# A change to a kernel

A Trainium2 kernel in Tile. Each change is traced through the code before it is run; then its result is given, and at the end why.

## The inputs

From the reference program:

~~~python
D_MODEL = 1024
BATCH = 1
SEQ = 512
DEPTH = 1
SSM_WIDTH = D_MODEL
SSM_GROUP = 16
SSM_GROUPS = SSM_WIDTH // SSM_GROUP
SSM_STATE = 64
SSM_CHUNK = 128
DT_MIN = 1e-3
DT_MAX = 1e-1
HEAD_DIM = 64
HEADS_PER_GROUP = D_MODEL // 128
DILATED_GROUPS = ((128, 1), (512, 4), (2048, 16))
N_DIL = len(DILATED_GROUPS)
ATTN_WIDTH = HEADS_PER_GROUP * HEAD_DIM
QKV_WIDTH = N_DIL * ATTN_WIDTH
ROPE_DIM = HEAD_DIM // 4
ROPE_THETA = 500000.0
Q_BLOCK = 128
NEG_INF = -1e30
EPS = 1e-6
SPLITS = (SSM_WIDTH, SSM_WIDTH, QKV_WIDTH, QKV_WIDTH, QKV_WIDTH, ATTN_WIDTH, D_MODEL, D_MODEL)
IN_WIDTH = sum(SPLITS)
kernel_name = "hybrid_s5_dilated_attn_gated_block"
~~~

The reference program's inputs, by name, type and shape:

~~~text
x: float32 [1, 512, 1024]
positions: int32 [1, 512]
norm_w: float32 [1, 1024]
w_in: float32 [1, 1024, 9216]
lam_re: float32 [1, 64, 64]
lam_im: float32 [1, 64, 64]
log_dt: float32 [1, 64]
b_re: float32 [1, 64, 64, 16]
b_im: float32 [1, 64, 64, 16]
c_re: float32 [1, 64, 16, 64]
c_im: float32 [1, 64, 16, 64]
d_skip: float32 [1, 1024]
w_glu: float32 [1, 1024, 1024]
q_norm_w: float32 [1, 3, 64]
k_norm_w: float32 [1, 3, 64]
w_ssm_out: float32 [1, 1024, 1024]
w_attn_out: float32 [1, 512, 1024]
w_o: float32 [1, 1024, 1024]
~~~

## The kernel

This version passes the check below. Parts that the changes do not touch are left out, as marked.

~~~python
import math
from contextlib import ExitStack
import numpy as np
import concourse.bass as bass
import concourse.tile as tile
from concourse import mybir
from concourse.masks import make_identity
from concourse._compat import with_exitstack
F32 = mybir.dt.float32
F32R = mybir.dt.float32r
I32 = mybir.dt.int32
AF = mybir.ActivationFunctionType
ALU = mybir.AluOpType
AX = mybir.AxisListType
PSUM = bass.MemoryType.PSUM
DRAM = bass.MemoryType.DRAM
P = 128
D = 1024
S = 512
KT = D // P
NB = S // P
G = 64
N = 64
Q = 16
T = 8
C = S // T
NJ = 8
NI = C // NJ
HD = 64
NP = 4
NG = 3
U0, ZS0, Q0, K0, V0, ZA0, RS0, RA0 = 0, 1024, 2048, 3584, 5120, 6656, 7168, 8192
EPS = 1e-6
BIG = 1e30
MAGIC = 12582912.0
# ... lines 36 to 38 left out
GELU_C = 0.7978845608028654
# ... lines 40 to 43 left out
PI_LO = float(np.nextafter(np.float32(math.pi), np.float32(0)))
INV_FREQ = [float(np.float32(np.float64(500000.0) ** np.float64(np.float32(-2.0 * i / 16.0)))) for i in range(8)]
@with_exitstack
def tile_hybrid_block(ctx: ExitStack, tc: tile.TileContext, x, positions, norm_w, w_in, lam_re, lam_im,
# ... lines 48 to 50 left out
    pe, act, dve, pool, sp = nc.tensor, nc.scalar, nc.vector, nc.gpsimd, nc.sync
    dbg = dbg or {}
    cst = ctx.enter_context(tc.tile_pool(name="cst", bufs=1))
    wp = ctx.enter_context(tc.tile_pool(name="wp", bufs=3))
    big = ctx.enter_context(tc.tile_pool(name="big", bufs=1))
    tmp = ctx.enter_context(tc.tile_pool(name="tmp", bufs=6))
    sml = ctx.enter_context(tc.tile_pool(name="sml", bufs=2))
    dram = ctx.enter_context(tc.tile_pool(name="dram", bufs=1, space=DRAM))
    ps_first = ExitStack()
    ps_p = ps_first.enter_context(tc.tile_pool(name="ps_p", bufs=3, space=PSUM))
    ps_g = ps_first.enter_context(tc.tile_pool(name="ps_g", bufs=5, space=PSUM))
    scr_t = big.tile([P, 4096], F32, name="scr", tag="s4")
    scr_o = [0]
    def scr(shape, dtype=F32):
        n = int(np.prod(shape[1:]))
        o = scr_o[0]
        scr_o[0] += n
        assert scr_o[0] <= 4096
        v = scr_t[0:shape[0], o:o + n]
        if len(shape) == 3:
            v = v.rearrange("p (a b) -> p a b", b=shape[2])
        elif len(shape) == 4:
            v = v.rearrange("p (a b c) -> p a b c", b=shape[2], c=shape[3])
        return v if dtype == F32 else v.bitcast(dtype)
    def bank(name):
        return ps_g.tile([P, 512], F32, name=name, tag="g")
    def t2k(name, dtype=F32):
        return tmp.tile([P, 512], dtype, name=name, tag="t2k")
    def split(hi, lo, src, scale=1.0, lo_eng=None):
        e = lo_eng or dve
        act.activation(hi, src, AF.Copy, scale=scale)
        if scale == 1.0:
            e.tensor_tensor(lo, src, hi.bitcast(F32), op=ALU.subtract)
        else:
            e.scalar_tensor_tensor(lo, src, scale, hi.bitcast(F32), op0=ALU.mult, op1=ALU.subtract)
    def rsqrt(y, v, shape, ta, tb, iters=3):
        dve.tensor_scalar(ta.bitcast(I32), v.bitcast(I32), 1, None, op0=ALU.logical_shift_right)
        dve.tensor_scalar(y.bitcast(I32), ta.bitcast(I32), -1.0, float(0x5F3759DF), op0=ALU.mult, op1=ALU.add)
        for _ in range(iters):
            dve.tensor_tensor(ta, y, y, op=ALU.mult)
            dve.scalar_tensor_tensor(tb, ta, -0.5, v, op0=ALU.mult, op1=ALU.mult)
            dve.scalar_tensor_tensor(y, tb, 1.5, y, op0=ALU.add, op1=ALU.mult)
    def mm3(o, lh, ll, rh, rl, first, last):
        pe.matmul(o, lh, rh, start=first, stop=False, skip_group_check=True)
        pe.matmul(o, lh, rl, start=False, stop=False, skip_group_check=True)
        pe.matmul(o, ll, rh, start=False, stop=last, skip_group_check=True)
# ... lines 97 to 99 left out
    def section(w, k0, k1, *cols):
        return [w[0][k0 * P:k1 * P, c:c + n] for c, n in cols]
    def cm_spec(w, c0, kts=KT):
        return (section(w, 0, kts, (c0, P)), kts, P)
    def tok_spec(w, *cols):
        return [(section(w, 4 * h, 4 * h + 4, *cols), 4, 256) for h in range(2)]
    def wide_spec(w, *cols):
        return [(section(w, 2 * h, 2 * h + 2, *cols), 2, 512) for h in range(4)]
# ... lines 108 to 120 left out
    def head(base, g, hp):
        return (base + g * 512 + hp * P, P)
# ... lines 123 to 137 left out
    def prefetch(n):
        while len(loaded) < min(n, len(plan)):
            loaded.append(load_w(*plan[len(loaded)]))
    def get_w():
        i = taken[0]
        taken[0] += 1
        prefetch(i + 1 + look)
        return loaded[i]
    def load_w(srcs, kts, cols):
        raw = wp.tile([P, kts, cols], F32, name="w_raw", tag="w_raw", bufs=2)
        w = cols // len(srcs)
        for i, s in enumerate(srcs):
            sp.dma_start(raw[:, :, i * w:(i + 1) * w], s.rearrange("(k p) c -> p k c", p=P))
        hi = wp.tile([P, kts, cols], F32R, name="w_hi", tag="w_hi")
        lo = wp.tile([P, kts, cols], F32R, name="w_lo", tag="w_lo")
        split(hi, lo, raw, lo_eng=lo_w[0])
        return hi, lo
    def cm_unit(rh, rl, kts=KT):
        hi, lo = get_w()
        ps = ps_p.tile([P, 512], F32, name="pj", tag="pj")
        for k in range(kts):
            mm3(ps, hi[:, k], lo[:, k], rh[:, k], rl[:, k], k == 0, k == kts - 1)
        return ps
    ident = cst.tile([P, P], F32, name="ident")
    make_identity(nc, ident)
    nw8 = big.tile([KT, P], F32, name="nw8", tag="s7a")
    act.dma_start(nw8, norm_w[0].rearrange("(k p) -> k p", p=P))
    nwc = cst.tile([P, KT], F32, name="nwc")
# ... lines 166 to 168 left out
    x_all = big.tile([P, NB, D], F32, name="x_all", tag="s3")
# ... lines 170 to 177 left out
    hT_hi = cst.tile([P, KT, S], F32R, name="hT_hi")
    hT_lo = cst.tile([P, KT, S], F32R, name="hT_lo")
# ... lines 180 to 184 left out
    junk = big.tile([P, D], F32, name="junk", tag="s6a")
# ... lines 186 to 209 left out
    if "hT" in dbg:
        sp.dma_start(dbg["hT"], hT_hi.bitcast(F32).rearrange("p k s -> p (k s)"))
    ud = dram.tile([8, Q, 8, T, C], F32, name="ud")
    Xs = big.tile([P, 2, NI, G // 2 * NJ], F32, name="Xs", tag="s2")
    Xsv = Xs.rearrange("p a i (g j) -> p a g j i", j=NJ)
    def load_u(j, Uj=None):
        if Uj is None:
            Uj = t2k("Uj")
        sp.dma_start(Uj, ud[j].rearrange("q g s c -> s q g c"))
        return Uj.rearrange("p (g c) -> p g c", g=8)
    def coef(dst, j, a1, a2, n0, n1, t, eng):
        n, ng = n1 - n0, dst.shape[1]
        sh = [P, ng, n, Q]
        gs = slice(ng * j, ng * j + ng)
        ar = AT[:, 0, gs, n0:n1].unsqueeze(3).broadcast_to(sh)
        ai = AT[:, 1, gs, n0:n1].unsqueeze(3).broadcast_to(sh)
        tv = t[:, 0:ng * n * Q].rearrange("p (g k q) -> p g k q", g=ng, k=n)
        dve.tensor_tensor(dst, a1.unsqueeze(2).broadcast_to(sh), ar, op=ALU.mult)
        eng.tensor_tensor(tv, a2.unsqueeze(2).broadcast_to(sh), ai, op=ALU.mult)
        dve.tensor_tensor(dst, dst, tv, op=ALU.add)
    def u_unit(j, ps=None):
        if ps is None:
            ps = cm_unit(hT_hi, hT_lo)
        uT = t2k("uT")
        act.copy(uT.rearrange("p (h r c) -> p r c h", h=2, r=4), ps.rearrange("p (r c h) -> p r c h", r=4, h=2))
        sp.dma_start(ud[j].rearrange("q g s c -> g q (s c)"), uT)
    def w_unit(j):
        ba = ab[j % 2][:, 0:8 * T * Q].rearrange("p (g k q) -> p g k q", g=8, k=T)
        g8 = slice(8 * j, 8 * j + 8)
        coef(ba, j, BB[:, g8], BB2[:, g8], 1, T + 1, ab[2], pool)
        W = big.tile([P, 8, P], F32, name="W", tag=("s6a", "s6b")[j % 2])
        for h in range(2):
            ps = bank("wps")
            for g in range(4):
                pe.transpose(ps[:, g * P:(g + 1) * P], ba[:, 4 * h + g].rearrange("p k q -> p (k q)"), ident)
            act.copy(W[:, 4 * h:4 * h + 4].rearrange("p g n -> p (g n)"), ps)
        return W
    def x_unit(j, W):
        Uj = load_u(j)
        ps = bank("xps")
        pv = ps.rearrange("p (a g c) -> p a g c", a=2, g=4)
        for g in range(8):
            for a in range(2):
                h = g % 2
                pe.matmul(pv[64 * h:64 * h + 64, a, g // 2, :], W[:, g, 64 * a:64 * a + 64], Uj[:, g, :],
                          start=True, stop=True, skip_group_check=True)
        for a in range(2):
            act.copy(Xsv[:, a, 4 * j:4 * j + 4], pv[:, a].rearrange("p g (j i) -> p g j i", j=NJ))
    first = [(get_w(), ps_p.tile([P, 512], F32, name="pj", tag="pj")) for _ in range(3)]
    for h in range(2):
        for (hi, lo), ps in first:
# ... lines 261 to 270 left out
    sp.dma_start(dt, log_dt.rearrange("o g -> g o"))
    def exp_exact(dst, src, shape, pfx):
        k = scr(shape)
        r = scr(shape)
# ... lines 275 to 288 left out
        dve.scalar_tensor_tensor(dst, dst, 1.0, m, op0=ALU.add, op1=ALU.mult)
        dve.tensor_tensor(dst, dst, pw2.bitcast(F32), op=ALU.mult)
# ... lines 291 to 300 left out
        act.activation(cs, r, AF.Sin, scale=0.5)
# ... lines 302 to 313 left out
    pw = big.tile([G, 2, 9, N], F32, name="pw", tag="s7a")
# ... lines 315 to 333 left out
    tq = big.tile([G, 2, 4, N], F32, name="tq", tag="s7b")
    for n in (1, 2, 4):
# ... lines 336 to 340 left out
        dve.tensor_tensor(tq[:, :, 0:n], a, bi_, op=ALU.mult)
        dve.tensor_tensor(o[:, 0], o[:, 0], tq[:, 1, 0:n], op=ALU.subtract)
        dve.tensor_tensor(o[:, 1], o[:, 1], tq[:, 0, 0:n], op=ALU.add)
    AT = cst.tile([P, 2, G, 9], F32, name="AT")
    fT = cst.tile([P, 2, G], F32, name="fT")
    pool.memset(AT[:, 0, :, 8:9], 1.0)
    pool.memset(AT[:, 1, :, 8:9], 0.0)
    for i in range(2):
        ps = bank("atp")
        for k in range(8):
            for h in range(2):
                pe.matmul(ps[64 * h:64 * h + 64, (7 - k) * G:(8 - k) * G], pw[:, i, k], ident[:G, :G], start=True, stop=True,
                          skip_group_check=True)
        act.copy(AT[:, i, :, 0:8], ps.rearrange("p (k g) -> p g k", k=8))
    ps = bank("ftp")
    for i in range(2):
        for h in range(2):
            pe.matmul(ps[64 * h:64 * h + 64, i * G:(i + 1) * G], pw[:, i, 8], ident[:G, :G], start=True, stop=True,
                      skip_group_check=True)
    act.copy(fT.rearrange("p a g -> p (a g)"), ps[:, 0:2 * G])
    A4 = cst.tile([P, 2, 2, G // 2], F32, name="A4")
    ATv = AT.rearrange("p a (g two) k -> p a two g k", two=2)
    for h in range(2):
        sl = slice(64 * h, 64 * h + 64)
        for i in range(2):
            pool.tensor_copy(A4[sl, i, i], ATv[sl, 0, h, :, 0])
        pool.tensor_copy(A4[sl, 1, 0], ATv[sl, 1, h, :, 0])
        pool.tensor_scalar(A4[sl, 0, 1], ATv[sl, 1, h, :, 0], -1.0, None, op0=ALU.mult)
    dd = big.tile([P, 4, G, Q], F32, name="dd", tag="s1")
    D1, D2, BB, BB2 = (dd[:, i] for i in range(4))
    bv = [b_re[0].rearrange("g n q -> n g q"), b_im[0].rearrange("g n q -> n g q")]
    sp.dma_start(D1[0:64], bv[0])
    sp.dma_start(D1[64:128], bv[1])
    sp.dma_start(D2[0:64], bv[1])
    sp.dma_start(D2[64:128], bv[0])
    pool.tensor_scalar(D2[0:64], D2[0:64], -1.0, None, op0=ALU.mult)
    nca = 8 * 9 * Q
    abt = big.tile([P, 4096], F32, name="ab", tag="s5")
    ab = [abt[:, i * nca:(i + 1) * nca] for i in range(3)]
    fr = fT[:, 0, :].unsqueeze(2).broadcast_to([P, G, Q])
    fi = fT[:, 1, :].unsqueeze(2).broadcast_to([P, G, Q])
    tbs = [t[:, 0:G * Q].rearrange("p (g q) -> p g q", g=G) for t in ab]
    pool.tensor_tensor(tbs[0], D2, fi, op=ALU.mult)
    dve.tensor_tensor(BB, D1, fr, op=ALU.mult)
    dve.tensor_tensor(BB, BB, tbs[0], op=ALU.add)
    pool.tensor_tensor(tbs[1], D1, fi, op=ALU.mult)
    dve.tensor_tensor(BB2, D2, fr, op=ALU.mult)
    dve.tensor_tensor(BB2, BB2, tbs[1], op=ALU.subtract)
    sgn = cst.tile([P, 1], F32, name="sgn")
    pool.memset(sgn[0:64], 1.0)
    pool.memset(sgn[64:128], -1.0)
    Ws = {}
    def wx(*js):
        for j in js:
            if j < 8:
                Ws[j] = w_unit(j)
            if j > 0:
                x_unit(j - 1, Ws.pop(j - 1))
# ... lines 399 to 401 left out
    sza = cst.tile([P, NP, S], F32, name="sza")
    gd = dram.tile([2, KT, P, S], F32, name="gd")
    def silu2(dst, ps):
        th = t2k("th")
        act.activation(th, ps, AF.Tanh, scale=0.5)
        dve.scalar_tensor_tensor(dst, th, 1.0, ps, op0=ALU.add, op1=ALU.mult)
    def za_unit(c):
        ps = cm_unit(hT_hi, hT_lo)
        silu2(sza[:, c], ps)
    def zs_unit(c):
        ps = cm_unit(hT_hi, hT_lo)
        z = t2k("z")
        silu2(z, ps)
        sp.dma_start(gd[0, c], z)
    def rs_unit(c):
        ps = cm_unit(hT_hi, hT_lo)
        th = t2k("th")
        act.activation(th, ps, AF.Tanh, scale=0.5)
        sp.dma_start(gd[1, c], th)
    rad = dram.tile([KT, P, S], F32, name="rad")
    def ra_unit(c):
        ps = cm_unit(hT_hi, hT_lo)
        th = t2k("th")
        act.activation(th, ps, AF.Tanh, scale=0.5)
        sp.dma_start(rad[c], th)
# ... lines 427 to 441 left out
    maskA = cst.tile([P, 2, P], F32, name="maskA")
    dve.tensor_scalar(maskA[:, 0], colt, rowt, BIG, op0=ALU.is_lt, op1=ALU.mult)
    dve.tensor_scalar(maskA[:, 1], colt, rowt, BIG, op0=ALU.is_gt, op1=ALU.mult)
    maskB = cst.tile([P, 2, P], F32, name="maskB")
# ... lines 446 to 462 left out
    wcol = cst.tile([P, NG, 2], F32, name="wcol")
    wps = bank("wcp")
    for g in range(NG):
        for a in range(2):
            wd = sml.tile([1, 2, HD], F32, name="wd", bufs=2)
# ... lines 468 to 473 left out
    tC = cst.tile([P, NG, NB, 2, 16], F32, name="tC")
    tS = cst.tile([P, NG, NB, 2, 16], F32, name="tS")
# ... lines 476 to 484 left out
    def tok_granule():
        pss = [ps_p.tile([P, 512], F32, name="pj", tag="pj") for _ in range(2)]
# ... lines 487 to 497 left out
    def v0_unit(hp, V):
        ps = cm_unit(hT_hi, hT_lo)
        vt = t2k("vt")
        act.copy(vt.rearrange("p (b r j) -> p r b j", r=4, b=4), ps.rearrange("p (r b j) -> p r b j", r=4, b=4))
        def finish():
            pt = bank("vtp")
            for b in range(NB):
                pe.transpose(pt[:, b * P:(b + 1) * P], vt[:, b * P:(b + 1) * P], ident)
            act.copy(V[:, 0].rearrange("p b c -> p (b c)"), pt)
        return finish
    def v_granule(hp, V):
        pss = tok_granule()
        for b in range(2):
            act.copy(V[:, 1:3, 2 * b:2 * b + 2], pss[b].rearrange("p (r g c) -> p g r c", r=2, g=2))
    def new_v():
        return big.tile([P, NG, NB, P], F32, name="V", tag="s6a")
    scn = big.tile([P, 4096], F32, name="scn", tag="s3")
    A4x = scn[:, 0:1024].rearrange("p (o a m) -> p o a m", o=2, a=2)
    tas = [scn[:, 1024 * i:1024 * i + 1024].rearrange("p (o a m) -> p o a m", o=2, a=2) for i in (1, 2)]
    E = scn[:, 3072:3584].rearrange("p (a m) -> p a m", a=2)
# ... lines 518 to 520 left out
    H = G // 2
# ... lines 522 to 535 left out
    def step(dst, prev, x):
        ta = tas[n_ta[0] % 2]
        n_ta[0] += 1
        dve.tensor_tensor(ta, prev.unsqueeze(1).broadcast_to([P, 2, 2, H * NJ]), A4x, op=ALU.mult)
        dve.tensor_tensor(dst, x, ta[:, :, 0], op=ALU.add)
        dve.tensor_tensor(dst, dst, ta[:, :, 1], op=ALU.add)
    Ev = E.rearrange("p a (g j) -> p a g j", j=NJ)
    def run_end(i):
        step(E, Xs[:, :, 0] if i == 1 else E, Xs[:, :, i])
    def run_carry(j):
        t = tas[0][:, :, :, 0:H]
        dve.tensor_tensor(t, Ev[:, :, :, j - 1].unsqueeze(1).broadcast_to([P, 2, 2, H]), A64, op=ALU.mult)
        cur = Ev[:, :, :, j]
        for i in range(2):
            dve.tensor_tensor(cur, cur, t[:, :, i], op=ALU.add)
    def run_first():
        ta = tas[1]
        dve.tensor_tensor(ta, E.unsqueeze(1).broadcast_to([P, 2, 2, H * NJ]), A4x, op=ALU.mult)
        tv = ta.rearrange("p o a (g j) -> p o a g j", j=NJ)
        xv_ = Xs[:, :, 0].rearrange("p a (g j) -> p a g j", j=NJ)
        for i in range(2):
            dve.tensor_tensor(xv_[:, :, :, 1:NJ], xv_[:, :, :, 1:NJ], tv[:, :, i, :, 0:NJ - 1], op=ALU.add)
    scan_work = [scan_tables]
    scan_work += [lambda i=i: run_end(i) for i in range(1, NI)]
    scan_work += [lambda j=j: run_carry(j) for j in range(1, NJ)]
    scan_work += [run_first]
    scan_work += [lambda i=i: step(Xs[:, :, i], Xs[:, :, i - 1], Xs[:, :, i]) for i in range(1, NI)]
    V = None
    fill = list(order)
    def filler():
        nonlocal V
        kind, c = fill.pop(0)
        if kind == "v0":
            V = new_v()
            v0_unit(0, V)()
        elif kind == "v":
            v_granule(0, V)
        else:
            {"za": za_unit, "zs": zs_unit, "rs": rs_unit, "ra": ra_unit}[kind](c)
# ... lines 575 to 577 left out
    gT_hi = big.tile([P, KT, S], F32R, name="gT_hi", tag="s3")
    gT_lo = big.tile([P, KT, S], F32R, name="gT_lo", tag="s4")
    Mb = [t.rearrange("p g q -> p (g q)").rearrange("p (g k) -> p g k", g=8) for t in (D1, D2, BB2)]
    for t in (D1, D2, BB2):
        pool.memset(t, 0.0)
    def ca_unit(j):
        cn = sml.tile([P, 2, P], F32, name="cn")
        rows = slice(j * P, (j + 1) * P)
        sp.dma_start(cn[:, 0, 0:64], c_re[0].rearrange("g p n -> (g p) n")[rows])
        sp.dma_start(cn[:, 0, 64:128], c_im[0].rearrange("g p n -> (g p) n")[rows])
        pool.tensor_copy(cn[:, 1, 0:64], cn[:, 0, 64:128])
        pool.tensor_copy(cn[:, 1, 64:128], cn[:, 0, 0:64])
        ps = bank("cps")
        for i in range(2):
            pe.transpose(ps[:, i * P:(i + 1) * P], cn[:, i], ident)
        p12 = sml.tile([P, 2, 8, Q], F32, name="p12")
        p12f = p12.rearrange("p a g q -> p a (g q)")
        dve.tensor_scalar(p12f[:, 0], ps[:, 0:P], sgn, None, op0=ALU.mult)
        act.activation(p12f[:, 1], ps[:, P:2 * P], AF.Copy, scale=-1.0)
        ca = ab[j % 3].rearrange("p (g k q) -> p g k q", g=8, k=9)
        for h in range(2):
            coef(ca[:, 4 * h:4 * h + 4], 2 * j + h, p12[:, 0, 4 * h:4 * h + 4], p12[:, 1, 4 * h:4 * h + 4], 0, 9,
                 abt[:, 3 * nca:], dve)
        dg = sml.tile([Q, 8, Q], F32, name="dg")
        sp.dma_start(dg.rearrange("q g p -> q (g p)"), d_skip[0:1, rows].to_broadcast([Q, P]))
        pool.tensor_tensor(dg, dg, ident[0:Q, 0:Q].unsqueeze(1).broadcast_to([Q, 8, Q]), op=ALU.mult)
        return ca, dg
    def m_unit(j, ca, dg):
        kt = big.tile([Q, 8, T, Q], F32, name="kt", tag=("s7a", "s7b")[j % 2])
        ps = bank("kps")
        for gg in range(8):
            a, b = gg % 4, gg // 4
            pe.matmul(ps[32 * a:32 * a + Q, b * P:(b + 1) * P], BB[:, 8 * j + gg, :], ca[:, gg, 1:9, :],
                      start=True, stop=True, skip_group_check=True, tile_position=(0, 32 * a))
        kv = kt.rearrange("q (b a) k p -> q a b (k p)", a=4)
        for a in range(4):
            act.copy(kv[:, a], ps[32 * a:32 * a + Q, 0:2 * P].rearrange("q (b m) -> q b m", b=2))
        pool.tensor_tensor(kt[:, :, T - 1, :], kt[:, :, T - 1, :], dg, op=ALU.add)
        M = Mb[j % 3]
        for t in range(T):
            pool.dma_start(M[Q * t:Q * t + Q, :, 0:P - Q * t], kt[:, :, t:].rearrange("q g k p -> q g (k p)"))
        return M
    def s_unit(j):
        o = 1024 + 8 * (C + 1) * (j % 2)
        Ss = uss[:, o:o + 8 * (C + 1)].rearrange("p (g c) -> p g c", g=8)
        pool.memset(Ss[:, :, 0:1], 0.0)
        Sv = Ss.rearrange("p (g two) c -> p two g c", two=2)
        for h in range(2):
            for a in range(2):
                act.copy(Sv[64 * a:64 * a + 64, h, :, 1:C + 1].rearrange("p g (j i) -> p g j i", j=NJ),
                         Xsv[64 * h:64 * h + 64, a, 4 * j:4 * j + 4])
        return Ss[:, :, 0:C]
    def y_unit(j, ca, M, Uj, Ss):
        ysb = t2k("ysb").rearrange("c (t m) -> c t m", t=4)
        ps = bank("yps")
        for g in range(8):
            o = [ps[64 - 64 * h:128 - 64 * h, g * C:(g + 1) * C] for h in range(2)]
            for h in range(2):
                pe.matmul(o[h], Uj[:, g, :], M[:, g, 64 * h:64 * h + 64], start=True, stop=False, skip_group_check=True)
            for h in range(2):
                pe.matmul(o[h], Ss[:, g, :], ca[:, g, 4 * h:4 * h + 4, :], start=False, stop=True,
                          skip_group_check=True)
        act.copy(ysb.rearrange("c t (g q) -> c g t q", q=Q), ps.rearrange("c (g t q) -> c g t q", g=8, t=4))
        return ysb
    def g_unit(j, ysb):
        yT = bank("yT")
        for r in range(NB):
            pe.transpose(yT[:, r * P:(r + 1) * P], ysb[:, NB - 1 - r], ident)
        yv = yT.rearrange("p (r h c) -> p r c h", h=2, r=4)
        s = t2k("gs")
        sv = s.rearrange("p (r c h) -> p r c h", r=4, h=2)
        act.copy(sv, yv)
        q = t2k("gq")
        act.activation(q, s, AF.Square, scale=math.sqrt(0.044715))
        dve.scalar_tensor_tensor(q, q, 1.0, s, op0=ALU.add, op1=ALU.mult)
        act.activation(q, q, AF.Tanh, scale=GELU_C)
        dve.scalar_tensor_tensor(q, q, 1.0, s, op0=ALU.add, op1=ALU.mult)
        split(gT_hi[:, j], gT_lo[:, j], q, scale=0.5)
    cas, dgs, Ms, Us, Ss_, ysbs = {}, {}, {}, {}, {}, {}
    for j in range(3):
        cas[j], dgs[j] = ca_unit(j)
# ... lines 659 to 665 left out
    uss = big.tile([P, 2 * 512 + 2 * 8 * (C + 1)], F32, name="uss", tag="s6b")
    for j in range(2):
        Us[j] = load_u(j, uss[:, 512 * (j % 2):512 * (j % 2) + 512])
    Ss_[0] = s_unit(0)
    for j in range(8):
# ... lines 671 to 673 left out
        ysbs[j] = y_unit(j, cas.pop(j), Ms.pop(j), Us.pop(j), Ss_.pop(j))
        if j + 3 < 8:
            cas[j + 3], dgs[j + 3] = ca_unit(j + 3)
        if j + 2 < 8:
            Us[j + 2] = load_u(j + 2, uss[:, 512 * (j % 2):512 * (j % 2) + 512])
        if j + 1 < 8:
            Ss_[j + 1] = s_unit(j + 1)
# ... lines 681 to 689 left out
    def wide_granule(th, tl, mid=None):
        pss = [ps_p.tile([P, 512], F32, name="pj", tag="pj") for _ in range(NB)]
        for kq in range(4):
            if mid:
                mid(kq)
            hi, lo = get_w()
            for r in range(NB):
                for k in range(2):
                    kk = 2 * kq + k
                    mm3(pss[r], th[:, kk, r * P:(r + 1) * P], tl[:, kk, r * P:(r + 1) * P], hi[:, k], lo[:, k],
                        kk == 0, kk == KT - 1)
        return pss
    def new_raw(i):
        return big.tile([P, NB, 256], F32, name="qraw", tag=("s7a", "s7b")[i])
    def qk_norm(gs, raws, sq):
        n = 4 * len(gs)
        v = sml.tile([P, 32], F32, name="qv", bufs=1)[:, 0:NB * n]
        rstd = sml.tile([P, 32], F32, name="qrstd", bufs=1)[:, 0:NB * n]
        qa = sml.tile([P, 32], F32, name="qa", bufs=1)[:, 0:NB * n]
        qb = sml.tile([P, 32], F32, name="qb", bufs=1)[:, 0:NB * n]
# ... lines 710 to 712 left out
        for i, (g, raw) in enumerate(zip(gs, raws)):
            rv = raw.rearrange("p r (h d) -> p r h d", h=4)
            dve.tensor_tensor(rv, rv, rs[:, :, 4 * i:4 * i + 4].unsqueeze(3).broadcast_to([P, NB, 4, HD]), op=ALU.mult)
            t1 = sml.tile([P, NB * 2, 2, 16], F32, name="rt1", bufs=1)
            t2 = sml.tile([P, NB * 2, 2, 16], F32, name="rt2", bufs=1)
# ... lines 718 to 742 left out
    def squares(sq, src):
        n = src.shape[1]
        s = t2k("qsq")
        act.activation(s[:, 0:n], src, AF.Square)
        sv = s[:, 0:n]
        sv = sv.rearrange("p (h d) -> p h d", d=HD) if len(sq.shape) == 2 else sv.rearrange("p (r h d) -> p r h d", r=2, d=HD)
        dve.tensor_reduce(sq, sv, AX.X, ALU.add)
    def qk_first(mid=None):
        pss = wide_granule(hT_hi, hT_lo, mid)
        raws = [new_raw(0), new_raw(1)]
        sq = sml.tile([P, NB, 8], F32, name="ssq")
        for r in range(NB):
            for i in range(2):
                act.copy(raws[i][:, r], pss[r][:, 256 * i:256 * i + 256])
            squares(sq[:, r], pss[r])
        qk_norm((0, 1), raws, sq)
        return raws
    def qk_second(hp, mid=None):
        pss = wide_granule(hT_hi, hT_lo, mid)
        raw = new_raw(0)
        V = new_v()
        sq = sml.tile([P, NB, 8], F32, name="ssq")[:, :, 0:4]
        for r in range(NB):
            act.copy(raw[:, r], pss[r][:, 0:256])
            squares(sq[:, r], pss[r][:, 0:256])
            act.copy(V[:, 1:3, r], pss[r][:, 256:512].rearrange("p (g c) -> p g c", g=2))
        qk_norm((2,), [raw], sq)
        return raw, V
    def qk_third(mid):
        pss = tok_granule()
        mid()
        raw = new_raw(0)
        sq = sml.tile([P, NB, 8], F32, name="ssq")[:, :, 0:4]
        for b in range(2):
            act.copy(raw[:, 2 * b:2 * b + 2].rearrange("p r c -> p (r c)"), pss[b])
            squares(sq[:, 2 * b:2 * b + 2], pss[b])
        qk_norm((2,), [raw], sq)
        return raw
    def scores(hp, QT, KA, KB):
        Pt = big.tile([P, 2, 2, NB, 256], F32, name="Pt", tag="s3")
        st = sml.tile([P, 2, 2, 2, NB], F32, name="st")
        def soft(h, kind, b, src):
            n0 = P if kind == 0 and b == 0 else 0
            o = Pt[:, h, kind, b, n0:256]
            nm = st[:, kind, 0, h, b:b + 1]
            dve.tensor_tensor_reduce(o, src[:, n0:256], (maskA_f, maskB_f)[kind][:, n0:256], 1.0, 3.0e38,
                                     ALU.add, ALU.min, nm)
            act.activation(o, o, AF.Exp, bias=nm, scale=-1.0, accum_out=st[:, kind, 1, h, b:b + 1])
# ... lines 791 to 814 left out
        sw = sml.tile([P, 2, 2, NB], F32, name="sw")
# ... lines 816 to 818 left out
        d = sml.tile([P, 2, 2, NB], F32, name="sd")
        nm = sml.tile([P, 2, NB], F32, name="snm")
        f = sml.tile([P, 2, 2, NB], F32, name="sf")
        lt = sml.tile([P, 2, NB], F32, name="slt")
# ... lines 823 to 830 left out
        dve.tensor_tensor(d, d, lt.unsqueeze(1).broadcast_to([P, 2, 2, NB]), op=ALU.mult)
        fb = sml.tile([P, 2, NB], F32, name="sfb")
# ... lines 833 to 843 left out
    def values(hp, Pt, V):
        ot = ps_o.tile([P, 512], F32, name="ot", tag="o")
        ov = ot.rearrange("d (r b j) -> d b r j", r=4, b=4)
        pend = []
        def pv(kind, bb, pts):
            for i in range(2):
                b = 2 * bb + i
# ... lines 851 to 888 left out
        at = t2k("at")
# ... lines 890 to 892 left out
    ps_p = ctx.enter_context(tc.tile_pool(name="ps_p2", bufs=4, space=PSUM))
    ps_g = ctx.enter_context(tc.tile_pool(name="ps_g2", bufs=3, space=PSUM))
    ps_o = ctx.enter_context(tc.tile_pool(name="ps_o", bufs=1, space=PSUM))
    yT_hi = big.tile([P, KT, S], F32R, name="yT_hi", tag="s1")
    yT_lo = big.tile([P, KT, S], F32R, name="yT_lo", tag="s2")
# ... lines 898 to 900 left out
        gs = t2k("gsum")
        pool.tensor_tensor(gs, gT_hi[:, c].bitcast(F32), gT_lo[:, c].bitcast(F32), op=ALU.add)
        pool.tensor_tensor(z, z, gs, op=ALU.mult)
        ps = cm_unit(gT_hi, gT_lo)
        th = t2k("gth")
        act.activation(th, ps, AF.Tanh, scale=0.5)
        dve.scalar_tensor_tensor(th, th, 1.0, z, op0=ALU.add, op1=ALU.mult)
        split(yT_hi[:, c], yT_lo[:, c], th, scale=0.25)
    m1 = big.tile([P, KT, S], F32, name="m1", tag="s5")
# ... lines 910 to 912 left out
        ps = cm_unit(yT_hi, yT_lo)
# ... lines 914 to 916 left out
    qkp = [big.tile([P, 4096], F32R, name="qkp", tag=t) for t in ("s1", "s2")]
    QT = [t[:, 0:1536].rearrange("p (g s) -> p g s", g=NG) for t in qkp]
    KA = [t[:, 1536:2048] for t in qkp]
    KB = [t[:, 2048:4096].rearrange("p (g h s) -> p g h s", g=2, h=2) for t in qkp]
# ... lines 921 to 927 left out
    QK = (QT, KA, KB)
    ptb = big.tile([P, 4, 512], F32, name="ptb", tag="s6b")
    PT = [ptb[:, i] for i in range(4)]
    aT = big.tile([P, 2, NP, S], F32R, name="aT", tag="s4")
    raws = qk_first()
    def turns():
        for g in range(2):
            qk_turn(g, raws[g], *QK)
# ... lines 936 to 938 left out
    for hp in range(NP):
        Pt = scores(hp, *QK)
        if hp < NP - 1:
            raws = qk_first()
            def mid(kq):
                if kq in (1, 2):
                    qk_turn(kq - 1, raws[kq - 1], *QK)
                if kq == 3:
                    values(hp, Pt, V)
            raw, V_next = qk_second(hp + 1, mid)
            V = V_next
# ... lines 950 to 960 left out
    mT_hi = big.tile([P, KT, S], F32R, name="mT_hi", tag="s1")
    mT_lo = big.tile([P, KT, S], F32R, name="mT_lo", tag="s2")
    for cc in range(KT // 2):
        hi, lo = get_w()
        for c2 in range(2):
# ... lines 966 to 968 left out
            ps = ps_p.tile([P, 512], F32, name="pj", tag="pj")
# ... lines 970 to 975 left out
    xr = big.tile([P, NB, D], F32, name="xr", tag="s3")
# ... lines 977 to 985 left out
_INS = ["x", "positions", "norm_w", "w_in", "lam_re", "lam_im", "log_dt", "b_re", "b_im", "c_re", "c_im",
        "d_skip", "w_glu", "q_norm_w", "k_norm_w", "w_ssm_out", "w_attn_out", "w_o"]
_OUTS = [((1, 512, 1024), "float32")]
def kernel(**inputs):
# ... lines 990 to 996 left out
    for name in _INS:
        a = _np.ascontiguousarray(inputs[name])
        arrays[f"in_{name}_dram"] = a
        args.append(nc.dram_tensor(f"in_{name}_dram", a.shape, _mybir.dt.from_np(a.dtype), kind="ExternalInput").ap())
    for i, (shape, dtype) in enumerate(_OUTS):
        dt = _mybir.dt.from_np(_np.dtype(dtype))
        args.append(nc.dram_tensor(f"out_{i}_dram", shape, dt, kind="ExternalOutput").ap())
# ... lines 1004 to 1009 left out
~~~

## The check

Each version is built for the chip and then run in the instruction-level simulator with its race detector on. The run must end, and the outputs must be finite and agree with the reference within bounds. A version can fail by a data race, a semaphore race, a deadlock, NaN or inf, wrong values, a read of memory that it has not written, or a refusal by the build. The simulator fills memory that was never written with NaN and refuses most reads of bytes that still belong to an earlier tile. Tile gives a tile its slot at its first write; tiles of one tag take their slots in the order in which the code first writes them, while other ready work may be reordered; a deadlock over slots is found when the kernel is built. The race detector takes semaphore waits and drains, with what follows from them, as order. Queue order serves between TensorE's matmuls and transposes, except in the row-tile case below; on another engine it does not order a compute instruction's write after an earlier compute instruction's read, whatever the distance. It also counts as data races, when nothing orders them, two engines on one PSUM bank and 32-partition quadrant, reads included; two matmuls from different row tiles of one tiling mode into one bank and quadrant; and two Pool instructions in which different Q7 cores both read or both write the same 16 partitions, the cores being counted from each operand's start partition. A wait on an engine's compute instruction covers its earlier compute instructions. Most reads of SBUF or PSUM bytes last written under another tensor's name are refused, padding included.

## Change 1, to the kernel above

~~~diff
--- before.py
+++ after.py
@@ -210,17 +210,17 @@
     if "hT" in dbg:
         sp.dma_start(dbg["hT"], hT_hi.bitcast(F32).rearrange("p k s -> p (k s)"))
     ud = dram.tile([8, Q, 8, T, C], F32, name="ud")
-    Xs = big.tile([P, 2, NI, G // 2 * NJ], F32, name="Xs", tag="s2")
-    Xsv = Xs.rearrange("p a i (g j) -> p a g j i", j=NJ)
+    Xs = big.tile([P, 2, G // 2, NI, NJ], F32, name="Xs", tag="s2")
+    Xsv = Xs.rearrange("p a g i j -> p a g (i j)")
     def load_u(j, Uj=None):
         if Uj is None:
             Uj = t2k("Uj")
         sp.dma_start(Uj, ud[j].rearrange("q g s c -> s q g c"))
         return Uj.rearrange("p (g c) -> p g c", g=8)
-    def coef(dst, j, a1, a2, n0, n1, t, eng):
+    def coef(dst, p0, a1, a2, n0, n1, t, eng):
         n, ng = n1 - n0, dst.shape[1]
         sh = [P, ng, n, Q]
-        gs = slice(ng * j, ng * j + ng)
+        gs = slice(p0, p0 + ng)
         ar = AT[:, 0, gs, n0:n1].unsqueeze(3).broadcast_to(sh)
         ai = AT[:, 1, gs, n0:n1].unsqueeze(3).broadcast_to(sh)
         tv = t[:, 0:ng * n * Q].rearrange("p (g k q) -> p g k q", g=ng, k=n)
@@ -231,30 +231,32 @@
         if ps is None:
             ps = cm_unit(hT_hi, hT_lo)
         uT = t2k("uT")
-        act.copy(uT.rearrange("p (h r c) -> p r c h", h=2, r=4), ps.rearrange("p (r c h) -> p r c h", r=4, h=2))
+        act.copy(uT.rearrange("p (h r i j) -> p r j i h", h=2, r=4, i=NI), ps.rearrange("p (r j i h) -> p r j i h", r=4, h=2, i=NI))
         sp.dma_start(ud[j].rearrange("q g s c -> g q (s c)"), uT)
     def w_unit(j):
-        ba = ab[j % 2][:, 0:8 * T * Q].rearrange("p (g k q) -> p g k q", g=8, k=T)
-        g8 = slice(8 * j, 8 * j + 8)
-        coef(ba, j, BB[:, g8], BB2[:, g8], 1, T + 1, ab[2], pool)
+        ba = ab[j % 2][:, 0:8 * T * Q].rearrange("p (a g k q) -> p a g k q", a=2, g=4, k=T)
+        p4 = slice(4 * j, 4 * j + 4)
+        for a in range(2):
+            coef(ba[:, a], 4 * j, BB[:, 1 + a, p4], BB[:, a, p4], 1, T + 1, ab[2][:, 512 * a:], pool)
         W = big.tile([P, 8, P], F32, name="W", tag=("s6a", "s6b")[j % 2])
         for h in range(2):
             ps = bank("wps")
             for g in range(4):
-                pe.transpose(ps[:, g * P:(g + 1) * P], ba[:, 4 * h + g].rearrange("p k q -> p (k q)"), ident)
+                pe.transpose(ps[:, g * P:(g + 1) * P], ba[:, h, g].rearrange("p k q -> p (k q)"), ident)
             act.copy(W[:, 4 * h:4 * h + 4].rearrange("p g n -> p (g n)"), ps)
         return W
     def x_unit(j, W):
         Uj = load_u(j)
         ps = bank("xps")
         pv = ps.rearrange("p (a g c) -> p a g c", a=2, g=4)
-        for g in range(8):
+        for g in range(4):
             for a in range(2):
-                h = g % 2
-                pe.matmul(pv[64 * h:64 * h + 64, a, g // 2, :], W[:, g, 64 * a:64 * a + 64], Uj[:, g, :],
-                          start=True, stop=True, skip_group_check=True)
+                for h in range(2):
+                    pe.matmul(pv[64 * h:64 * h + 64, a, g, :], W[:, 4 * a + g, 64 * h:64 * h + 64], Uj[:, 2 * g + h, :],
+                              start=True, stop=True, skip_group_check=True)
         for a in range(2):
-            act.copy(Xsv[:, a, 4 * j:4 * j + 4], pv[:, a].rearrange("p g (j i) -> p g j i", j=NJ))
+            act.copy(Xsv[:, a, 4 * j:4 * j + 4, NJ:C], pv[:, a, :, 0:C - NJ])
+            act.copy(Xsv[:, a, 4 * j:4 * j + 4, 0:NJ], pv[:, a, :, C - NJ:C])
     first = [(get_w(), ps_p.tile([P, 512], F32, name="pj", tag="pj")) for _ in range(3)]
     for h in range(2):
         for (hi, lo), ps in first:
@@ -341,54 +343,48 @@
         dve.tensor_tensor(tq[:, :, 0:n], a, bi_, op=ALU.mult)
         dve.tensor_tensor(o[:, 0], o[:, 0], tq[:, 1, 0:n], op=ALU.subtract)
         dve.tensor_tensor(o[:, 1], o[:, 1], tq[:, 0, 0:n], op=ALU.add)
-    AT = cst.tile([P, 2, G, 9], F32, name="AT")
-    fT = cst.tile([P, 2, G], F32, name="fT")
+    H = G // 2
+    AT = cst.tile([P, 2, H, 9], F32, name="AT")
+    fT = cst.tile([P, 2, H], F32, name="fT")
     pool.memset(AT[:, 0, :, 8:9], 1.0)
     pool.memset(AT[:, 1, :, 8:9], 0.0)
+    idg = ident[:G, :G].rearrange("p (m two) -> p two m", two=2)
+    ps = bank("atp")
     for i in range(2):
-        ps = bank("atp")
         for k in range(8):
             for h in range(2):
-                pe.matmul(ps[64 * h:64 * h + 64, (7 - k) * G:(8 - k) * G], pw[:, i, k], ident[:G, :G], start=True, stop=True,
+                o = i * 8 * H + (7 - k) * H
+                pe.matmul(ps[64 * h:64 * h + 64, o:o + H], pw[:, i, k], idg[:, h], start=True, stop=True,
                           skip_group_check=True)
-        act.copy(AT[:, i, :, 0:8], ps.rearrange("p (k g) -> p g k", k=8))
+        act.copy(AT[:, i, :, 0:8], ps[:, i * 8 * H:(i + 1) * 8 * H].rearrange("p (k g) -> p g k", k=8))
     ps = bank("ftp")
     for i in range(2):
         for h in range(2):
-            pe.matmul(ps[64 * h:64 * h + 64, i * G:(i + 1) * G], pw[:, i, 8], ident[:G, :G], start=True, stop=True,
+            pe.matmul(ps[64 * h:64 * h + 64, i * H:(i + 1) * H], pw[:, i, 8], idg[:, h], start=True, stop=True,
                       skip_group_check=True)
-    act.copy(fT.rearrange("p a g -> p (a g)"), ps[:, 0:2 * G])
-    A4 = cst.tile([P, 2, 2, G // 2], F32, name="A4")
-    ATv = AT.rearrange("p a (g two) k -> p a two g k", two=2)
+    act.copy(fT.rearrange("p a g -> p (a g)"), ps[:, 0:2 * H])
+    A4 = cst.tile([P, 2, 2, H], F32, name="A4")
+    for i in range(2):
+        pool.tensor_copy(A4[:, i, i], AT[:, 0, :, 0])
+    pool.tensor_copy(A4[:, 1, 0], AT[:, 1, :, 0])
+    pool.tensor_scalar(A4[:, 0, 1], AT[:, 1, :, 0], -1.0, None, op0=ALU.mult)
+    dd = big.tile([P, 4096], F32, name="dd", tag="s1")
+    D1 = dd[:, 0:1024].rearrange("p (a g q) -> p a g q", a=2, g=H)
+    BB = dd[:, 2560:4096].rearrange("p (a g q) -> p a g q", a=3, g=H)
+    bv = [b[0].rearrange("(m two) n q -> two n m q", two=2) for b in (b_re, b_im)]
     for h in range(2):
-        sl = slice(64 * h, 64 * h + 64)
-        for i in range(2):
-            pool.tensor_copy(A4[sl, i, i], ATv[sl, 0, h, :, 0])
-        pool.tensor_copy(A4[sl, 1, 0], ATv[sl, 1, h, :, 0])
-        pool.tensor_scalar(A4[sl, 0, 1], ATv[sl, 1, h, :, 0], -1.0, None, op0=ALU.mult)
-    dd = big.tile([P, 4, G, Q], F32, name="dd", tag="s1")
-    D1, D2, BB, BB2 = (dd[:, i] for i in range(4))
-    bv = [b_re[0].rearrange("g n q -> n g q"), b_im[0].rearrange("g n q -> n g q")]
-    sp.dma_start(D1[0:64], bv[0])
-    sp.dma_start(D1[64:128], bv[1])
-    sp.dma_start(D2[0:64], bv[1])
-    sp.dma_start(D2[64:128], bv[0])
-    pool.tensor_scalar(D2[0:64], D2[0:64], -1.0, None, op0=ALU.mult)
+        for a in range(2):
+            sp.dma_start(D1[64 * h:64 * h + 64, a], bv[a][h])
     nca = 8 * 9 * Q
     abt = big.tile([P, 4096], F32, name="ab", tag="s5")
     ab = [abt[:, i * nca:(i + 1) * nca] for i in range(3)]
-    fr = fT[:, 0, :].unsqueeze(2).broadcast_to([P, G, Q])
-    fi = fT[:, 1, :].unsqueeze(2).broadcast_to([P, G, Q])
-    tbs = [t[:, 0:G * Q].rearrange("p (g q) -> p g q", g=G) for t in ab]
-    pool.tensor_tensor(tbs[0], D2, fi, op=ALU.mult)
-    dve.tensor_tensor(BB, D1, fr, op=ALU.mult)
-    dve.tensor_tensor(BB, BB, tbs[0], op=ALU.add)
-    pool.tensor_tensor(tbs[1], D1, fi, op=ALU.mult)
-    dve.tensor_tensor(BB2, D2, fr, op=ALU.mult)
-    dve.tensor_tensor(BB2, BB2, tbs[1], op=ALU.subtract)
-    sgn = cst.tile([P, 1], F32, name="sgn")
-    pool.memset(sgn[0:64], 1.0)
-    pool.memset(sgn[64:128], -1.0)
+    fr, fi = (fT[:, i:i + 1, :].unsqueeze(3).broadcast_to([P, 2, H, Q]) for i in range(2))
+    tb = ab[0][:, 0:1024].rearrange("p (a g q) -> p a g q", a=2, g=H)
+    pool.tensor_tensor(tb, D1, fi, op=ALU.mult)
+    dve.tensor_tensor(BB[:, 1:3], D1, fr, op=ALU.mult)
+    dve.tensor_tensor(BB[:, 2], BB[:, 2], tb[:, 0], op=ALU.add)
+    dve.tensor_tensor(BB[:, 1], BB[:, 1], tb[:, 1], op=ALU.subtract)
+    act.activation(BB[:, 0], BB[:, 2], AF.Copy, scale=-1.0)
     Ws = {}
     def wx(*js):
         for j in js:
@@ -536,12 +532,16 @@
     def step(dst, prev, x):
         ta = tas[n_ta[0] % 2]
         n_ta[0] += 1
-        dve.tensor_tensor(ta, prev.unsqueeze(1).broadcast_to([P, 2, 2, H * NJ]), A4x, op=ALU.mult)
-        dve.tensor_tensor(dst, x, ta[:, :, 0], op=ALU.add)
-        dve.tensor_tensor(dst, dst, ta[:, :, 1], op=ALU.add)
+        sh = [P, 2, 2 * H, NJ]
+        dve.tensor_tensor(ta.rearrange("p o a (g j) -> p o (a g) j", j=NJ),
+                          prev.rearrange("p a g j -> p (a g) j").unsqueeze(1).broadcast_to(sh),
+                          A4x.rearrange("p o a (g j) -> p o (a g) j", j=NJ), op=ALU.mult)
+        tv = ta.rearrange("p o a (g j) -> p o a g j", j=NJ)
+        dve.tensor_tensor(dst, x, tv[:, :, 0], op=ALU.add)
+        dve.tensor_tensor(dst, dst, tv[:, :, 1], op=ALU.add)
     Ev = E.rearrange("p a (g j) -> p a g j", j=NJ)
     def run_end(i):
-        step(E, Xs[:, :, 0] if i == 1 else E, Xs[:, :, i])
+        step(Ev, Xs[:, :, :, 1] if i == 1 else Ev, Xs[:, :, :, (i + 1) % NI])
     def run_carry(j):
         t = tas[0][:, :, :, 0:H]
         dve.tensor_tensor(t, Ev[:, :, :, j - 1].unsqueeze(1).broadcast_to([P, 2, 2, H]), A64, op=ALU.mult)
@@ -549,17 +549,14 @@
         for i in range(2):
             dve.tensor_tensor(cur, cur, t[:, :, i], op=ALU.add)
     def run_first():
-        ta = tas[1]
-        dve.tensor_tensor(ta, E.unsqueeze(1).broadcast_to([P, 2, 2, H * NJ]), A4x, op=ALU.mult)
-        tv = ta.rearrange("p o a (g j) -> p o a g j", j=NJ)
-        xv_ = Xs[:, :, 0].rearrange("p a (g j) -> p a g j", j=NJ)
-        for i in range(2):
-            dve.tensor_tensor(xv_[:, :, :, 1:NJ], xv_[:, :, :, 1:NJ], tv[:, :, i, :, 0:NJ - 1], op=ALU.add)
+        S0 = Xs[:, :, :, 0]
+        dve.tensor_copy(S0[:, :, :, 1:NJ], Ev[:, :, :, 0:NJ - 1])
+        dve.memset(S0[:, :, :, 0:1], 0.0)
     scan_work = [scan_tables]
     scan_work += [lambda i=i: run_end(i) for i in range(1, NI)]
     scan_work += [lambda j=j: run_carry(j) for j in range(1, NJ)]
     scan_work += [run_first]
-    scan_work += [lambda i=i: step(Xs[:, :, i], Xs[:, :, i - 1], Xs[:, :, i]) for i in range(1, NI)]
+    scan_work += [lambda i=i: step(Xs[:, :, :, i], Xs[:, :, :, i - 1], Xs[:, :, :, i]) for i in range(1, NI)]
     V = None
     fill = list(order)
     def filler():
@@ -577,27 +574,28 @@
         wx(*js)
     gT_hi = big.tile([P, KT, S], F32R, name="gT_hi", tag="s3")
     gT_lo = big.tile([P, KT, S], F32R, name="gT_lo", tag="s4")
-    Mb = [t.rearrange("p g q -> p (g q)").rearrange("p (g k) -> p g k", g=8) for t in (D1, D2, BB2)]
-    for t in (D1, D2, BB2):
-        pool.memset(t, 0.0)
+    Mb = [dd[:, o:o + 1024].rearrange("p (g k) -> p g k", g=8) for o in (0, 1024, 2048)]
+    for M in Mb:
+        pool.memset(M, 0.0)
+    idp = ident.rearrange("p (m two q) -> p two m q", two=2, q=Q)
     def ca_unit(j):
-        cn = sml.tile([P, 2, P], F32, name="cn")
+        cn = sml.tile([P, P], F32, name="cn")
         rows = slice(j * P, (j + 1) * P)
-        sp.dma_start(cn[:, 0, 0:64], c_re[0].rearrange("g p n -> (g p) n")[rows])
-        sp.dma_start(cn[:, 0, 64:128], c_im[0].rearrange("g p n -> (g p) n")[rows])
-        pool.tensor_copy(cn[:, 1, 0:64], cn[:, 0, 64:128])
-        pool.tensor_copy(cn[:, 1, 64:128], cn[:, 0, 0:64])
+        sp.dma_start(cn[:, 0:64], c_re[0].rearrange("g p n -> (g p) n")[rows])
+        sp.dma_start(cn[:, 64:128], c_im[0].rearrange("g p n -> (g p) n")[rows])
         ps = bank("cps")
-        for i in range(2):
-            pe.transpose(ps[:, i * P:(i + 1) * P], cn[:, i], ident)
-        p12 = sml.tile([P, 2, 8, Q], F32, name="p12")
-        p12f = p12.rearrange("p a g q -> p a (g q)")
-        dve.tensor_scalar(p12f[:, 0], ps[:, 0:P], sgn, None, op0=ALU.mult)
-        act.activation(p12f[:, 1], ps[:, P:2 * P], AF.Copy, scale=-1.0)
-        ca = ab[j % 3].rearrange("p (g k q) -> p g k q", g=8, k=9)
-        for h in range(2):
-            coef(ca[:, 4 * h:4 * h + 4], 2 * j + h, p12[:, 0, 4 * h:4 * h + 4], p12[:, 1, 4 * h:4 * h + 4], 0, 9,
-                 abt[:, 3 * nca:], dve)
+        for i in range(3):
+            a = i % 2
+            for h in range(2):
+                pe.matmul(ps[64 * h:64 * h + 64, 64 * i:64 * i + 64], cn[:, 64 * a:64 * a + 64], idp[:, h],
+                          start=True, stop=True, skip_group_check=True)
+        p3 = sml.tile([P, 3, 4, Q], F32, name="p3")
+        p3f = p3.rearrange("p a g q -> p (a g q)")
+        act.copy(p3f[:, 0:64], ps[:, 0:64])
+        act.activation(p3f[:, 64:192], ps[:, 64:192], AF.Copy, scale=-1.0)
+        ca = ab[j % 3].rearrange("p (a g k q) -> p a g k q", a=2, g=4, k=9)
+        for a in range(2):
+            coef(ca[:, a], 4 * j, p3[:, a], p3[:, a + 1], 0, 9, abt[:, 3 * nca:], dve)
         dg = sml.tile([Q, 8, Q], F32, name="dg")
         sp.dma_start(dg.rearrange("q g p -> q (g p)"), d_skip[0:1, rows].to_broadcast([Q, P]))
         pool.tensor_tensor(dg, dg, ident[0:Q, 0:Q].unsqueeze(1).broadcast_to([Q, 8, Q]), op=ALU.mult)
@@ -606,9 +604,11 @@
         kt = big.tile([Q, 8, T, Q], F32, name="kt", tag=("s7a", "s7b")[j % 2])
         ps = bank("kps")
         for gg in range(8):
-            a, b = gg % 4, gg // 4
-            pe.matmul(ps[32 * a:32 * a + Q, b * P:(b + 1) * P], BB[:, 8 * j + gg, :], ca[:, gg, 1:9, :],
-                      start=True, stop=True, skip_group_check=True, tile_position=(0, 32 * a))
+            a, b, h, m = gg % 4, gg // 4, gg % 2, gg // 2
+            for c in range(2):
+                sl = slice(64 * h, 64 * h + 64)
+                pe.matmul(ps[32 * a:32 * a + Q, b * P:(b + 1) * P], BB[sl, 1 + c, 4 * j + m, :], ca[sl, c, m, 1:9, :],
+                          start=c == 0, stop=c == 1, skip_group_check=True, tile_position=(64 * h, 32 * a))
         kv = kt.rearrange("q (b a) k p -> q a b (k p)", a=4)
         for a in range(4):
             act.copy(kv[:, a], ps[32 * a:32 * a + Q, 0:2 * P].rearrange("q (b m) -> q b m", b=2))
@@ -617,35 +617,34 @@
         for t in range(T):
             pool.dma_start(M[Q * t:Q * t + Q, :, 0:P - Q * t], kt[:, :, t:].rearrange("q g k p -> q g (k p)"))
         return M
-    def s_unit(j):
-        o = 1024 + 8 * (C + 1) * (j % 2)
-        Ss = uss[:, o:o + 8 * (C + 1)].rearrange("p (g c) -> p g c", g=8)
-        pool.memset(Ss[:, :, 0:1], 0.0)
-        Sv = Ss.rearrange("p (g two) c -> p two g c", two=2)
+    def y_unit(j, ca, M, Uj):
+        ysb = t2k("ysb").rearrange("c (t m) -> c t m", t=4)
+        ps = [bank("yps") for _ in range(2)]
+        def o(m, h, f):
+            return ps[h][64 - 64 * f:128 - 64 * f, m * C:(m + 1) * C]
+        for m in range(4):
+            for h in range(2):
+                for f in range(2):
+                    pe.matmul(o(m, h, f), Uj[:, 2 * m + h, :], M[:, 2 * m + h, 64 * f:64 * f + 64], start=m == 0, stop=False,
+                              skip_group_check=True)
+        for m in range(4):
+            for a in range(2):
+                for f in range(2):
+                    for h in range(2):
+                        sl = slice(64 * h, 64 * h + 64)
+                        pe.matmul(o(m, h, f), Xsv[sl, a, 4 * j + m], ca[sl, a, m, 4 * f:4 * f + 4, :], start=False,
+                                  stop=a == 1, skip_group_check=True)
+        yv = ysb.rearrange("c t (m two q) -> c two m t q", two=2, q=Q)
         for h in range(2):
-            for a in range(2):
-                act.copy(Sv[64 * a:64 * a + 64, h, :, 1:C + 1].rearrange("p g (j i) -> p g j i", j=NJ),
-                         Xsv[64 * h:64 * h + 64, a, 4 * j:4 * j + 4])
-        return Ss[:, :, 0:C]
-    def y_unit(j, ca, M, Uj, Ss):
-        ysb = t2k("ysb").rearrange("c (t m) -> c t m", t=4)
-        ps = bank("yps")
-        for g in range(8):
-            o = [ps[64 - 64 * h:128 - 64 * h, g * C:(g + 1) * C] for h in range(2)]
-            for h in range(2):
-                pe.matmul(o[h], Uj[:, g, :], M[:, g, 64 * h:64 * h + 64], start=True, stop=False, skip_group_check=True)
-            for h in range(2):
-                pe.matmul(o[h], Ss[:, g, :], ca[:, g, 4 * h:4 * h + 4, :], start=False, stop=True,
-                          skip_group_check=True)
-        act.copy(ysb.rearrange("c t (g q) -> c g t q", q=Q), ps.rearrange("c (g t q) -> c g t q", g=8, t=4))
+            act.copy(yv[:, h], ps[h][:, 0:256].rearrange("c (m t q) -> c m t q", m=4, t=4))
         return ysb
     def g_unit(j, ysb):
         yT = bank("yT")
         for r in range(NB):
             pe.transpose(yT[:, r * P:(r + 1) * P], ysb[:, NB - 1 - r], ident)
-        yv = yT.rearrange("p (r h c) -> p r c h", h=2, r=4)
+        yv = yT.rearrange("p (r h i j) -> p r j i h", h=2, r=4, i=NI)
         s = t2k("gs")
-        sv = s.rearrange("p (r c h) -> p r c h", r=4, h=2)
+        sv = s.rearrange("p (r j i h) -> p r j i h", r=4, h=2, i=NI)
         act.copy(sv, yv)
         q = t2k("gq")
         act.activation(q, s, AF.Square, scale=math.sqrt(0.044715))
@@ -653,7 +652,7 @@
         act.activation(q, q, AF.Tanh, scale=GELU_C)
         dve.scalar_tensor_tensor(q, q, 1.0, s, op0=ALU.add, op1=ALU.mult)
         split(gT_hi[:, j], gT_lo[:, j], q, scale=0.5)
-    cas, dgs, Ms, Us, Ss_, ysbs = {}, {}, {}, {}, {}, {}
+    cas, dgs, Ms, Us, ysbs = {}, {}, {}, {}, {}
     for j in range(3):
         cas[j], dgs[j] = ca_unit(j)
         if j < 2:
@@ -663,21 +662,18 @@
         filler()
         for f in scan_work[i * len(scan_work) // n_scan:(i + 1) * len(scan_work) // n_scan]:
             f()
-    uss = big.tile([P, 2 * 512 + 2 * 8 * (C + 1)], F32, name="uss", tag="s6b")
+    uss = big.tile([P, 2 * 512], F32, name="uss", tag="s6b")
     for j in range(2):
         Us[j] = load_u(j, uss[:, 512 * (j % 2):512 * (j % 2) + 512])
-    Ss_[0] = s_unit(0)
     for j in range(8):
         if j + 2 < 8:
             Ms[j + 2] = m_unit(j + 2, cas[j + 2], dgs[j + 2])
         filler()
-        ysbs[j] = y_unit(j, cas.pop(j), Ms.pop(j), Us.pop(j), Ss_.pop(j))
+        ysbs[j] = y_unit(j, cas.pop(j), Ms.pop(j), Us.pop(j))
         if j + 3 < 8:
             cas[j + 3], dgs[j + 3] = ca_unit(j + 3)
         if j + 2 < 8:
             Us[j + 2] = load_u(j + 2, uss[:, 512 * (j % 2):512 * (j % 2) + 512])
-        if j + 1 < 8:
-            Ss_[j + 1] = s_unit(j + 1)
         if j > 0:
             g_unit(j - 1, ysbs.pop(j - 1))
     if fill:
~~~

### Trace

1. Hunks in the diff's order.
 - `Xs` becomes [P,2,32,NI,NJ] in tag s2; `Xsv` merges (i j).
 - `coef` takes a pair offset `p0`.
 - `u_unit` permutes columns to (i j).
 - `w_unit` builds real and imaginary parts per group pair; `x_unit` runs 16 matmuls and two shifted copies per part.
 - `AT`, `fT`, `A4`, `dd`, `D1` and `BB` are halved and re-laid; `sgn`, `D2` and `BB2` go.
 - `step`, `run_end` and `run_first` use the new `Xs`.
 - `Mb` is three views of `dd`; `ca_unit` uses `idp` and `p3`; `m_unit` contracts 64 rows per half.
 - `s_unit` goes, `y_unit` uses two banks, `g_unit` un-permutes, `uss` shrinks.

2. Does the column order stay consistent? C=64, NI=NJ=8. `ps` reads as (r j i h), so token chunk c = 8j+i; `uT` stores (h r i j), so the column is 8i+j. `load_u` keeps the columns, and `g_unit` reads `yT` as (r h i j) into (r j i h). Write and undo match.

3. Are those copies legal in dimensions? `uT.rearrange(... "p r j i h")` has strides 64, 1, 8, 256, which is four free dimensions that do not merge. The other side is contiguous. On the same grounds `g_unit` reads PSUM with four. The Trainium skill's SBUF page describes an operand as a start address, step/count pairs in a 4-D tensor layout, and a separate channel count, so four free steps fit that layout. The DVE page on scalar operands gives the two-source tensor_tensor only 3-D patterns, and `step` merges (a g) to stay at three. No printed line decides the limit of the ScalarE copy itself, so this stays a small build risk.

4. `AT`: `idg[:, h]` takes columns 2m+h, so the output [64,32] is `pw[2m+h, n]` at partitions 64h. Offset `i*256 + (7-k)*32`: i=0,k=7 gives 0; i=1,k=0 gives 480, ending at 512. Both i share one bank, and `act.copy` of i=0 sits before the PE writes of i=1. Tile serialises such same-bank accesses of two engines within one tile, and `start=True` clears bits and not data. `fT` fills 64 columns and reads `ps[:, 0:64]`. `AT[...,8:9]` is set by the memsets. Closed.

5. `BB`: `D1` holds (re, im) from four DMAs covering both partition halves and both a. BB[1]=re·fr, BB[2]=im·fr; then BB[2]+=re·fi, BB[1]-=im·fi, BB[0]=-BB[2]. Columns 2560 to 4096 are 1536 = 3·32·16. `w_unit` a=0 gives Re·ar - Im·ai; a=1 gives Im·ar + Re·ai. Scratch is `ab[2]` 0:512 and 512:1024 of 1152. Right product.

6. `W`: transposing `ba[:, h, g]` (h being the part) gives [kq, (half n)] in `W[:, 4h+g]`. `x_unit` reads `W[:, 4a+g, 64h:...]` against `Uj[:, 2g+h]`: for g=3, a=1, h=1 this is W[7] and group 7. Each matmul uses all 128 rows and its own columns, with nothing to accumulate, so clearing bits is harmless.

7. The scan. Input X_i lands in slot i+1, and X_7 in slot 0 (`0:NJ` from `C-NJ:C`). `run_end(1)`: A·slot1 + slot2 = A·X_0+X_1. i=4 adds slot 5 = X_4. i=7 adds slot (8%8)=0 = X_7. `run_carry` is unchanged. `run_first` then sets slot 0 to `Ev` of run j-1 and zero for j=0, after X_7 was consumed. `step` i=1: A·slot0+X_0; i=7: A·slot6+X_6. Each slot is now the state entering its chunk, which `s_unit` formerly made by shifting. Merging (a g) holds: `Xs` strides 2048 = 32·64, `Ev` 256 = 32·8. `A4` and `A4x` keep shape; `scan_tables` is partly left out but receives the same values from `A4`.

8. Does `Mb[2]`, columns 2048:3072, destroy `BB`? It overlaps 2560:3072, which is BB[:,0]. `m_unit` reads only `BB[sl, 1 + c]`, from 3072. BB[:,0] is read only by `w_unit`, and the `wx` loop precedes the memset in the code; Tile tracks the overlap as a write after read. The suspicion dies on `1 + c`.

9. `ca_unit`: `idp[:, h]` selects rows (m, h, q), giving re, im, re in columns 0:192 of `cps`. `p3` = re, -im, -re. a=0: re·ar - im·ai; a=1: -im·ar - re·ai, the negated imaginary part, as Re(CA·S) needs. ca fills 2·4·9·16 = 1152; scratch needs 576 of 640. `p3` is written in full (0:64, 64:192) before `coef`. The printed uses of `sgn` and `D2` are gone.

10. `m_unit` row tiles: a=gg%4 and h=gg%2, so quadrant a sees only row tile 64·(a%2). gg=0 goes to quadrant 0 row 0, gg=1 to quadrant 1 row 64, gg=5 to quadrant 1 row 64, gg=7 to quadrant 3 row 64. No bank and quadrant receives both row tiles. The c=0, c=1 pair is consecutive, and gg+4's start clears bits only after gg's group has finished. Positions (0 or 64, 32a) match the operand and output starts, as the TensorE page requires.

11. `y_unit`: bank `ps[h]`, quadrants by f. m=0 starts and clears the bank for those two quadrants; m=1..3 find clear bits in their own columns and overwrite, per the PSUM page. All direct terms then precede the state terms, so no later start clears an open sum. State matmuls: row tile h goes only to bank h, so two 64-row tiles never share a bank. Could the 128-row write and the row-64 accumulate race in bank 1? They are of different tiling modes, and the 128-row matmul covers those rows; the stated conflict is between row tiles of one mode. Nothing printed makes that a conflict, though it is the tightest ordering here. Output partitions 64-64f match the old ones, and `yv[:, h]` reads columns 0:256, all written, into three free dimensions.

12. Slots: `y_unit` takes two of five "g" banks, yps[0] then yps[1] in code order, each released by an ACT copy that waits only on PE. `uss` and `cn` shrink, `p3` is smaller than `p12`, and `dd` has the old size. `Xs` stays live until the last `y_unit`; `yT_lo` in s2 is written afterwards. No waiting cycle appears.

13. Weighing: arithmetic, bits, row tiles and lifetimes hold. The riskiest new access is the row-tiled accumulate of `Xsv[sl, a, 4 * j + m]`, closed by `return ps[h][64 - 64 * f:128 - 64 * f, ...]`. What remains is a possible refusal of the four-dimension ScalarE copies, then the mixed-mode order in step 11. The forecast is a pass.

Verdict before the run: it passes the check (chance of passing: 74 in 100).

### Result

The version passed the check. It also gave the right result on a Trainium2 chip.

## Why change 1 passed

A near version failed with a data race:

~~~text
PsumBankConflict: PSUM bank conflict (core 0): PE WRITE(yps_1953) and the earlier PE WRITE(yps_1953) both use PSUM bank 4, partitions 64-95, and nothing orders them: the earlier instruction is PE instruction #1074 and engine PE is only synchronized with PE instructions through #1043. PSUM collision: two Tensor Engine matmuls from different row tiles (stationary operands at SBUF partitions 0 and 64, tiling mode 64x64) write the same PSUM bank quadrant (partitions 64-127 and 64-127) without ordering. The PE array runs different row tiles of one tiling mode concurrently; on trn2 this is NRT error 1004 (PSUM_COLLISION) at 4 or more fp32 columns per matmul and silently wrong sums at 1-2 columns.
[cut]
~~~

From that version to this one (the hunks that bear on the fault; one other is left out):

~~~diff
--- before.py
+++ after.py
@@ -620,18 +620,22 @@
     def y_unit(j, ca, M, Uj):
         ysb = t2k("ysb").rearrange("c (t m) -> c t m", t=4)
-        ps = bank("yps")
+        ps = [bank("yps") for _ in range(2)]
+        def o(m, h, f):
+            return ps[h][64 - 64 * f:128 - 64 * f, m * C:(m + 1) * C]
         for m in range(4):
-            o = [[ps[64 - 64 * f:128 - 64 * f, (2 * m + h) * C:(2 * m + h + 1) * C] for f in range(2)] for h in range(2)]
             for h in range(2):
                 for f in range(2):
-                    pe.matmul(o[h][f], Uj[:, 2 * m + h, :], M[:, 2 * m + h, 64 * f:64 * f + 64], start=True, stop=False,
+                    pe.matmul(o(m, h, f), Uj[:, 2 * m + h, :], M[:, 2 * m + h, 64 * f:64 * f + 64], start=m == 0, stop=False,
                               skip_group_check=True)
+        for m in range(4):
             for a in range(2):
                 for f in range(2):
                     for h in range(2):
                         sl = slice(64 * h, 64 * h + 64)
-                        pe.matmul(o[h][f], Xsv[sl, a, 4 * j + m], ca[sl, a, m, 4 * f:4 * f + 4, :], start=False,
+                        pe.matmul(o(m, h, f), Xsv[sl, a, 4 * j + m], ca[sl, a, m, 4 * f:4 * f + 4, :], start=False,
                                   stop=a == 1, skip_group_check=True)
-        act.copy(ysb.rearrange("c t (g q) -> c g t q", q=Q), ps.rearrange("c (g t q) -> c g t q", g=8, t=4))
+        yv = ysb.rearrange("c t (m two q) -> c two m t q", two=2, q=Q)
+        for h in range(2):
+            act.copy(yv[:, h], ps[h][:, 0:256].rearrange("c (m t q) -> c m t q", m=4, t=4))
         return ysb
     def g_unit(j, ysb):
~~~

The riskiest place is the state sum in `y_unit`. Its stationary operand `Xsv[sl, a, 4 * j + m]` starts at partition 0 for h=0 and 64 for h=1, so the two run as different 64-row tiles. The PSUM page and the message give the deciding rule: two row tiles of one tiling mode must not write one bank and quadrant unordered. `return ps[h][64 - 64 * f:128 - 64 * f, m * C:(m + 1) * C]` gives each row tile its own bank.

The near version had one `ps = bank("yps")` for both h. Its message names `yps_1953`, partitions 64-127, operands at 0 and 64, mode 64x64: an h=0 and an h=1 state matmul at f=0, since only the state matmuls on `yps` have 64-row operands and f=0 gives partitions 64-127. Before the change `Ss[:, g, :]` covered all 128 rows, so there were no row tiles.

The new loop order, with the direct terms of all four m before any state term, also needs `start=m == 0`. By the PSUM page, `start=True` clears the bank's bits on the written quadrants. In the near version the h=1 start would clear h=0's bits, and h=0's first state matmul would overwrite its direct term. Here the first direct matmul in each bank and quadrant pair starts it; later m find clear bits and overwrite their own columns, and all direct terms precede all state terms.

The trace in hindsight. The forecast was right. Step 11 decided it: row tile h goes only to bank h, and the only starts come at m=0. Step 1 is false in "`AT`, `fT`, `A4`, `dd`, `D1` and `BB` are halved": only `AT` and `fT` are. `A4` keeps [P,2,2,32], `dd` keeps 4096 columns, `D1` keeps 1024, and `BB` grows from 1024 to 1536. Step 12 is false in "an ACT copy that waits only on PE": the copy also writes `ysb`, so it can wait for a `t2k` slot. Step 7 calls `scan_tables` partly left out, but only its name in `scan_work` is printed, so that part of the step rested on unseen code. The result settles step 3's doubt over four-dimension ScalarE copies and step 11's over the 128-row and 64-row matmuls in one bank; the run on the chip gave the right result.

To carry over. When a 128-row contraction is split into two 64-row halves, check that matmuls from different row tiles of one tiling mode never write one PSUM bank and quadrant unordered. Check also that no later `start=True` there clears the bits of a sum still open.
